# A change to a kernel

A Trainium2 kernel in raw Bass. Each change is traced through the code before it is run; then its result is given, and at the end why.

## The inputs

From the reference program:

~~~python
D_MODEL = 1024
BATCH = 1
SEQ = 512
DEPTH = 2
CHUNK = 64
Q_BLOCK = 128
D_RNN = 1024
N_RNN_BLOCKS = 8
RNN_BLOCK = D_RNN // N_RNN_BLOCKS
CONV_WIDTH = 4
LRU_C = 8.0
N_HEADS = 16
HEAD_DIM = 64
D_ATTN = N_HEADS * HEAD_DIM
D_FF = 2816
EPS = 1e-6
N_BRANCH = 2
OFF_LRU_X = 0
OFF_LRU_G = OFF_LRU_X + D_RNN
OFF_Q = OFF_LRU_G + D_RNN
OFF_K = OFF_Q + D_ATTN
OFF_V = OFF_K + D_ATTN
OFF_F = OFF_V + D_ATTN
OFF_GATE = OFF_F + N_HEADS
D_IN = OFF_GATE + N_BRANCH * D_MODEL
DEPTH_2 = 1
MEM_LEN = 256
NEG_INF = -1e30
CONV_WIDTH_2 = 512
CONV_KERNEL = 31
NSA_HEADS = 8
NSA_WIDTH = NSA_HEADS * HEAD_DIM
NSA_KV_GROUPS = 2
HEADS_PER_GROUP = NSA_HEADS // NSA_KV_GROUPS
KV_WIDTH = NSA_KV_GROUPS * HEAD_DIM
MIX_WIDTH = CONV_WIDTH_2 + NSA_WIDTH
ROT_DIM = HEAD_DIM // 4
ROPE_THETA = 500000.0
CMP_BLOCK = 32
CMP_STRIDE = 16
CMP_HIDDEN = 128
SEL_BLOCK = 64
N_SELECT = 16
N_LOCAL_SEL = 2
FORCED_SCORE = 1e9
WINDOW = 512
WIN_Q_BLOCK = 128
SEL_Q_CHUNK = 32
MEM_HEADS = 4
def setup_inputs(seed=0):
    out = dict(first_inputs(seed))
    for name, value in second_inputs(seed + 1).items():
        if name != "x":
            out[name + "_2"] = value
    return out
def setup_inputs(seed=0):
    import zlib
    import numpy as np
    out = dict(_drawn_inputs(seed))
    spreads = {}
    factors = {'g_ffn1': 4.264,
     'g_mix': 4.881,
     'b_gate': 8.0,
     'b_a': 8.0,
     'b_x': 8.0,
     'g_q': 8.0,
     'g_k': 8.0,
     'g_ffn2': 5.128,
     'mix_norm_g_2': 7.314,
     'conv_dw_b_2': 4.234,
     'conv_ln_g_2': 7.425,
     'conv_ln_b_2': 8.0,
     'cmp_pos_2': 8.0,
     'cmp_b1_2': 8.0,
     'cmp_b2_2': 8.0,
     'mem_q_norm_g_2': 8.0,
     'mem_kv_norm_g_2': 8.0,
     'peer_norm_g_2': 8.0,
     'peer_w_q_2': 4.932,
     'peer_sub_keys_2': 4.938,
     'peer_u_2': 5.479,
     'peer_v_2': 4.963,
     'final_norm_g_2': 2.819}
    for name, (base, spread) in spreads.items():
        noise = np.random.default_rng([zlib.crc32(name.encode()), seed]).standard_normal(out[name].shape)
        drawn = base * np.exp(spread * noise) if base else spread * noise
        out[name] = __import__('jax').numpy.asarray(drawn.astype(out[name].dtype))
    for name, factor in factors.items():
        out[name] = (out[name] * factor).astype(out[name].dtype)
    return out
~~~

## The kernel

This version passes the check below. Parts that the changes do not touch are left out, as marked.

~~~python
import numpy as np
import concourse.bass as bass
from concourse import mybir
from contextlib import ExitStack
F32 = mybir.dt.float32
F32R = mybir.dt.float32r
U32 = mybir.dt.uint32
I32 = mybir.dt.int32
ACT = mybir.ActivationFunctionType
ALU = mybir.AluOpType
AX = mybir.AxisListType
P = 128
D = 1024
S = 512
DC = D // P
# ... lines 16 to 18 left out
HEADS = 16
# ... lines 20 to 24 left out
PRM = {}
for _n, _w in (("g_ffn1", 8), ("g_mix", 8), ("g_ffn2", 8), ("b_gate", 16), ("conv_w", 32), ("conv_b", 8),
               ("b_a", 8), ("b_x", 8), ("lam", 8), ("b_f", 1), ("g_q", 1), ("g_k", 1)):
    PRM[_n] = (sum(w for _, w in PRM.values()), _w)
NPRM = sum(w for _, w in PRM.values())
LAYER_TILES = (("up", 22), ("down", 11), ("v", 1), ("lx", 4), ("lg", 1), ("wax", 1), ("lg", 3), ("lru", 8), ("f", 1),
               ("v", 3), ("qk", 8), ("attn", 8), ("wo", 4), ("up", 22), ("down", 11))
# ... lines 32 to 39 stand in the diff
        self.t, self.n, self.ph = 0, 0, 0
    def enter_layer(self, layer):
        self.base_q, self.base_n, self.base_ph = layer * (TL // 2), layer * PN_LAYER, layer * PHASES_LAYER
        self.t, self.n, self.ph = 0, 0, 0
    def leave_layers(self):
        assert (self.t, self.n, self.ph) == (TL, PN_LAYER, PHASES_LAYER), (self.t, self.n, self.ph)
        self.enter_layer(LAYERS)
class Tile:
    def __init__(self, cur, i, j, pairs):
        self.i, self.j = i, j
        self.k = i * 2 + j
        self.p = (cur.t + j) % 2
        self.t = cur.base_q * 2 + i * 2 + (cur.t + j)
        self.loads = cur.base_q + i + (cur.t + j) // 2
        self.next_p = 1 - self.p
        self.next_loads = cur.base_q + i + (cur.t + j + 1) // 2
        self.n = cur.base_n + i * (2 * pairs) + (cur.n + pairs * j)
        self.b = 2 * ((cur.n + pairs * j) % 2)
def one_tile(cur):
    tile = Tile(cur, 0, 0, 1)
    cur.t += 1
    cur.n += 1
    return tile
def tiles(eng, cur, count, pairs=1):
    half = count // 2
    if half > 1:
        with eng.Fori(0, half) as i:
            for j in (0, 1):
                yield Tile(cur, i, j, pairs)
    elif half:
        for j in (0, 1):
            yield Tile(cur, 0, j, pairs)
    if count % 2:
        yield Tile(cur, 0, count - 1, pairs)
    cur.t += count
    cur.n += count * pairs
# ... lines 76 to 80 left out
    def sem(self, name):
        if name not in self.sems:
            self.sems[name] = self.stack.enter_context(self.nc.semaphore(name))
        return self.sems[name]
def phase_end(c, eng, cur):
    eng.drain().then_inc(c.sem("phase_done"), 1)
    cur.ph += 1
    eng.wait_ge(c.sem("phase_done"), cur.base_ph * 3 + 3 * cur.ph)
    carry_wait(c, eng)
def carry_wait(c, eng):
    eng.sem_inc(c.sem("wait_carried"), 1)
def sp_weight_loads(c, sp, stream, first, count, between):
# ... lines 93 to 96 left out
    half = count // 2
# ... lines 98 to 109 left out
def act_split(c, act, t, p, loads):
    act.wait_ge(c.sem(f"w_loaded{p}"), loads * 16 + 16)
    act.wait_ge(c.sem("tile_done"), t + 1)
    for half in range(2):
        cols = slice(half * TILE // 2, (half + 1) * TILE // 2)
        c.nc.scalar.activation(c.WH[p][:, cols], c.RAW[p][:, cols], ACT.Copy).then_inc(c.sem("w_hi"), 1)
def dve_split(c, dve, t, p):
    for half in range(2):
# ... lines 118 to 121 left out
def act_next(c, act, tile):
    act_split(c, act, tile.t + 1, tile.next_p, tile.next_loads)
def dve_next(c, dve, tile):
    dve_split(c, dve, tile.t + 1, tile.next_p)
def pe_half(c, pe, t, half):
    pe.wait_ge(c.sem("w_split"), t * 2 + (half + 1))
def mm3(c, out, wh, wl, xh, xl, start, stop):
    c.nc.tensor.matmul(out, wh, xh, start=start, stop=False)
    c.nc.tensor.matmul(out, wh, xl, start=False, stop=False)
    return c.nc.tensor.matmul(out, wl, xh, start=False, stop=stop)
def pe_pair_tile(c, pe, tile, XH, XL, width=S):
    pe_half(c, pe, tile.t, 0)
    pe.wait_ge(c.sem("ps_done"), tile.n + 1)
    WH = c.WH[tile.p][:, :].rearrange("p (k m c) -> p k m c", k=DC, m=2)
    WL = c.WL[tile.p][:, :].rearrange("p (k m c) -> p k m c", k=DC, m=2)
    for k in range(DC):
        if k == DC // 2:
            pe_half(c, pe, tile.t, 1)
        for m in range(2):
            last = mm3(c, c.PB[:, tile.b + m, :width], WH[:, k, m, :], WL[:, k, m, :],
                       XH[:, k, :width], XL[:, k, :width], k == 0, k == DC - 1)
    last.then_inc(c.sem("tile_done"), 1)
# ... lines 144 to 148 left out
def act_raw(c, act, v, N, X, g, XH, chunks=range(DC), width=S, fresh=True):
# ... lines 150 to 154 left out
def dve_raw(c, dve, v, X, g, XH, XL, chunks=range(DC), width=S):
# ... lines 156 to 159 left out
            .then_inc(c.sem("xn_lo"), 1)
# ... lines 161 to 164 left out
        last = c.nc.gpsimd.tensor_tensor(N.SQ[:, 0, :width], N.SQ[:, 0, :width], N.SQ[:, k, :width], ALU.add)
# ... lines 166 to 168 left out
def pe_sum(c, pe, v, N, width=S, tokens=False):
    pe.wait_ge(c.sem("sq_sum"), v + 1)
    if tokens:
        for tb in range(width // P):
            c.nc.tensor.matmul(c.PB[:, 5, tb:tb + 1], N.SQ[:, 0, tb * P:tb * P + P], c.ONES[:, 0:1],
                               start=True, stop=True)
    c.nc.tensor.matmul(c.PB[:, 4, :width], c.ONES[:, :], N.SQ[:, 0, :width], start=True, stop=True)\
        .then_inc(c.sem("norm_sum"), 1)
# ... lines 177 to 190 left out
def act_chase(c, act, w, N, free, between=None):
    for k in range(DC):
        act.wait_ge(c.sem("nx_ready"), w * DC + (k + 1))
        free(k)
        c.nc.scalar.activation(c.XH[:, k, :], N.SQ[:, k, :], ACT.Copy).then_inc(c.sem("nx_hi"), 1)
        if k == 3 and between:
            between()
def dve_chase(c, dve, w, N, g, between=None):
    V = c.nc.vector
    def low(k):
        dve.wait_ge(c.sem("nx_hi"), w * DC + (k + 1))
        V.tensor_tensor(c.XL[:, k, :], N.SQ[:, k, :], c.XH[:, k, :].bitcast(F32), ALU.subtract)\
            .then_inc(c.sem("nx_lo"), 1)
    for k in range(DC):
        V.scalar_tensor_tensor(out=N.SQ[:, k, :], in0=c.X[:, k, :], scalar=g(k), in1=N.RB[:, :],
                               op0=ALU.mult, op1=ALU.mult).then_inc(c.sem("nx_ready"), 1)
# ... lines 207 to 212 left out
def pe_first_tile(c, pe, tile, lo, base, XH, XL, width=S, middle=None):
    pe_half(c, pe, tile.t, 0)
    pe.wait_ge(c.sem("ps_done"), tile.n + 1)
    WH = c.WH[tile.p][:, :].rearrange("p (k m c) -> p k m c", k=DC, m=2)
    WL = c.WL[tile.p][:, :].rearrange("p (k m c) -> p k m c", k=DC, m=2)
    for k in range(DC):
        pe.wait_ge(c.sem(lo), base + (k + 1))
        if k == DC // 2:
            pe_half(c, pe, tile.t, 1)
        for m in range(2):
            last = mm3(c, c.PB[:, tile.b + m, :width], WH[:, k, m, :], WL[:, k, m, :],
                       XH[:, k, :width], XL[:, k, :width], k == 0, k == DC - 1)
        if k == DC - 1:
            last.then_inc(c.sem("tile_done"), 1)
        if k == 2 and middle:
            middle()
def pe_raw_tokens(c, pe, cur, v, w, N):
    tile = one_tile(cur)
    pe_half(c, pe, tile.t, 0)
    pe.wait_ge(c.sem("ps_done"), tile.n + 1)
    pe.wait_ge(c.sem("x_new"), x_stage(v) * DC + DC)
    WH = c.WH[tile.p][:, :].rearrange("p (k c) -> p k c", k=DC)
    WL = c.WL[tile.p][:, :].rearrange("p (k c) -> p k c", k=DC)
    for k in range(DC):
        pe.wait_ge(c.sem("xn_lo"), v * DC + (k + 1))
# ... lines 238 to 243 left out
        last.then_inc(c.sem("chunk_used" if k < DC - 1 else "tile_done"), 1)
        if k == 2:
            pe_sum(c, pe, v, N, tokens=True)
def act_raw_tokens(c, act, tile, u, OUT):
    act.wait_ge(c.sem("tile_done"), tile.t + 3)
    act.wait_ge(c.sem("tok_ready"), u + 1)
    for tb, bank in enumerate((tile.b, tile.b + 1, 6, 7)):
        last = c.nc.scalar.activation(OUT[:, tb, :], c.PB[:, bank, :256], ACT.Copy, scale=c.RT[:, tb:tb + 1])
    last.then_inc(c.sem("ps_done"), 1)
def act_mix_head(c, act, cur, v, w, N, OUT):
# ... lines 254 to 256 left out
    def free(k):
        if k < DC - 1:
            act.wait_ge(c.sem("chunk_used"), w * (DC - 1) + (k + 1))
        else:
            act.wait_ge(c.sem("tile_done"), tile.t + 3)
# ... lines 262 to 267 left out
def up_tiles(eng, cur):
    yield one_tile(cur)
    for tile in tiles(eng, cur, FC - 1):
        tile.k = tile.k + 1
        yield tile
# ... lines 273 to 279 stand in the diff
    late = 2 * ((cur.n - 1) % 2)
    early = 2 - late
    for tile, k0 in down_tiles(pe, cur):
        WH = c.WH[tile.p][:, :].rearrange("p (k m c) -> p k m c", k=2, m=DC)
        WL = c.WL[tile.p][:, :].rearrange("p (k m c) -> p k m c", k=2, m=DC)
        pe.wait_ge(c.sem("h_lo"), f * FC + (tile.k * 2 + 2))
        def part(m, kk):
# ... lines 287 to 289 left out
        if k0 == FC // 2 - 1:
            pe_half(c, pe, tile.t, 1)
            for m in range(DC):
                part(m, 0)
                part(m, 1).then_inc(c.sem("x_part" if m < DC - 1 else "tile_done"), 1)
# ... lines 295 to 302 left out
                        pe.wait_ge(c.sem("ps_done"), end + 1)
# ... lines 304 to 306 left out
                        pe.wait_ge(c.sem("ps_done"), end + 2)
# ... lines 308 to 310 left out
        last.then_inc(c.sem("tile_done"), 1)
# ... lines 312 to 325 left out
def act_ffn(c, act, cur, f, v, first_down=None):
    N = c.NORM_FFN
    for tile in up_tiles(act, cur):
# ... lines 329 to 335 left out
        c.nc.scalar.activation(c.HH[:, tile.k, :], c.PROD[:, s, :], ACT.Copy).then_inc(c.sem("h_hi"), 1)
# ... lines 337 to 340 left out
def dve_ffn(c, dve, cur, f, v, first_down=None, low=None):
    V = c.nc.vector
    N = c.NORM_FFN
    for tile in up_tiles(dve, cur):
# ... lines 345 to 348 left out
        dve.wait_ge(c.sem("tile_done"), tile.t + 3)
        V.tensor_tensor(c.PB[:, 6 + s, :], c.PB[:, tile.b, :], N.RB[:, :], ALU.mult).then_inc(c.sem("up_scaled"), 1)
        V.tensor_tensor(c.PROD[:, s, :], c.PB[:, tile.b + 1, :], N.RB[:, :], ALU.mult).then_inc(c.sem("ps_done"), 1)
# ... lines 352 to 355 left out
        V.tensor_tensor(c.HL[:, tile.k, :], c.PROD[:, s, :], c.HH[:, tile.k, :].bitcast(F32),
                        ALU.subtract).then_inc(c.sem("h_lo"), 1)
# ... lines 358 to 365 left out
            dve.wait_ge(c.sem("tile_done"), tile.t + 3)
        xs = c.X[:, m, :]
        V.scalar_tensor_tensor(out=xs, in0=c.PB[:, m, :], scalar=0.5, in1=xs,
                               op0=ALU.mult, op1=ALU.add).then_inc(c.sem("x_new"), 1)
# ... lines 370 to 376 left out
def pe_lru(c, pe, cur, l):
# ... lines 378 to 382 left out
    for tile in tiles(pe, cur, 1, 0):
        pe_half(c, pe, tile.t, 1)
        WH = c.WH[tile.p][:, :].rearrange("p (g k c) -> p g k c", g=2, k=DC)
        WL = c.WL[tile.p][:, :].rearrange("p (g k c) -> p g k c", g=2, k=DC)
# ... lines 387 to 389 left out
            pe.wait_ge(c.sem("ps_done"), n + 1)
# ... lines 391 to 395 left out
        last.then_inc(c.sem("tile_done"), 1)
# ... lines 397 to 400 left out
def act_lru(c, act, cur, l):
    A = c.nc.scalar
    base = l * DC
    def gelu(tile, at):
        act.wait_ge(c.sem("tile_done"), tile.t + 3)
        act.wait_ge(c.sem("ps_done"), tile.n + 2)
        A.activation(c.LG[:, at:at + 2, :], c.PB[:, tile.b:tile.b + 2, :], ACT.Gelu_apprx_tanh)\
            .then_inc(c.sem("ps_done"), 1)
    def decay(k):
# ... lines 410 to 414 left out
        A.activation(c.AA[:, k, :], c.AA[:, k, :], ACT.Exp, scale=c.SPN[:, l, k:k + 1]).then_inc(c.sem("decay"), 1)
# ... lines 416 to 422 left out
    for k in range(4):
# ... lines 424 to 427 left out
        A.activation(c.YH[:, k * 2:k * 2 + 2, :], c.XR[:, k * 2:k * 2 + 2, :], ACT.Copy).then_inc(c.sem("conv_hi"), 1)
# ... lines 429 to 431 left out
    for tile in tiles(act, cur, 1, 0):
        act_next(c, act, tile)
        for k, n, b in wax_pairs(cur):
            if k < DC - 1:
                act.wait_ge(c.sem("gates_full"), l * (DC - 1) + k + 1)
            else:
                act.wait_ge(c.sem("tile_done"), tile.t + 3)
# ... lines 439 to 444 left out
                .then_inc(c.sem("ps_done"), 1)
# ... lines 446 to 454 left out
    for j in range(2):
        tile = one_tile(cur)
        act_next(c, act, tile)
        if j == 0:
            root(DC - 1)
# ... lines 460 to 473 stand in the diff
    base = l * DC
    w, b = PRM["conv_w"][0], PRM["conv_b"][0]
    at = PRM["g_mix"][0]
    dve_mix_head(c, dve, cur, l * 3 + 1, l, c.NORM_MIX, lambda k: c.PR[:, l, at + k:at + k + 1])
    for t in range(4):
# ... lines 479 to 482 left out
            dve.wait_ge(c.sem("ps_done"), tile.n + 2)
        dve.wait_ge(c.sem("tile_done"), tile.t + 3)
# ... lines 485 to 499 left out
        last.then_inc(c.sem("ps_done"), 1)
# ... lines 501 to 510 left out
            dve.wait_ge(c.sem("ps_done"), n + 3)
# ... lines 512 to 514 left out
    def one_less(k):
        dve.wait_ge(c.sem("decay"), base + k + 1)
        V.scalar_tensor_tensor(out=c.ZX[:, k, :], in0=c.ZX[:, k, :], scalar=1.0, in1=c.PB[:, 6 + k % 2, :],
                               op0=ALU.add, op1=ALU.mult).then_inc(c.sem("one_less"), 1)
# ... lines 519 to 523 left out
    def low(k):
        dve.wait_ge(c.sem("y_hi"), base + k + 1)
        return V.tensor_tensor(c.YL[:, k, :], c.PB[:, 6 + k % 2, :], c.YH[:, k, :].bitcast(F32), ALU.subtract)
# ... lines 527 to 534 left out
    for j in range(2):
# ... lines 536 to 540 left out
            dve.wait_ge(c.sem("ps_done"), lg.n + 3)
        for k in ((0, 1, 2, 3, 4, 5), (6, 7))[j]:
            V.tensor_tensor(c.PB[:, 6 + k % 2, :], c.ZX[:, k, :], c.LG[:, k, :], ALU.mult).then_inc(c.sem("lru_y"), 1)
            if k:
# ... lines 545 to 629 stand in the diff
def act_residual(c, act, cur, half_way=None):
    for j in range(4):
        act_next(c, act, one_tile(cur))
        if j == 1 and half_way:
            half_way()
def dve_residual(c, dve, cur, low=None, half_way=None):
    for j in range(4):
        tile = one_tile(cur)
        dve_next(c, dve, tile)
        dve.wait_ge(c.sem("tile_done"), tile.t + 3)
        xs = c.X[:, j * 2:j * 2 + 2, :]
        c.nc.vector.tensor_tensor(xs, xs, c.PB[:, tile.b:tile.b + 2, :], ALU.add).then_inc(c.sem("ps_done"), 1)
# ... lines 642 to 654 left out
def pe_steps(c, pe, st):
# ... lines 656 to 659 left out
    def turn(j):
        pe.wait_ge(c.sem("p_ready"), st.count + (j + 3))
        pe.wait_ge(c.sem("pt_copied"), st.count + (j + 1))
        for kb, w in blocks(st.steps[j]["nk"]):
            last = c.nc.tensor.transpose(c.PB[:w, 4 + j % 2, kb * P:kb * P + P],
                                         st.PM[:, j % 2, kb * P:kb * P + w], c.IDENT[:, :])
        last.then_inc(c.sem("pt_ready"), 1)
    def product(j):
        step = st.steps[j]
        pe.wait_ge(c.sem("pt_copied"), st.count + (j + 3))
        if step["nk"] <= 32:
            carry_wait(c, pe)
# ... lines 672 to 705 left out
def act_steps(c, act, st):
    for j, step in enumerate(st.steps):
# ... lines 708 to 710 left out
        c.nc.scalar.activation(st.PM[:, j % 2, :nk], c.PB[:, 6 + j % 2, :nk], ACT.Exp,
                               bias=c.NM[:, j % 2:j % 2 + 1], scale=1.0, accum_out=st.SUM[:, st.sums[j]:st.sums[j] + 1])\
            .then_inc(c.sem("p_ready"), 1)
PAIRS = HEADS // 2
JS = [(hh, qb) for hh in range(2) for qb in range(QB)]
def pe_values(c, pe, cur, count, XH, XL, tokens=S):
    for tile in tiles(pe, cur, count):
        pe_token_tile(c, pe, tile, XH, XL, tokens)
def pe_token_tile(c, pe, tile, XH, XL, tokens=S):
    pe_half(c, pe, tile.t, 0)
    pe.wait_ge(c.sem("ps_done"), tile.n + 1)
    WH = c.WH[tile.p][:, :].rearrange("p (k c) -> p k c", k=DC)
    WL = c.WL[tile.p][:, :].rearrange("p (k c) -> p k c", k=DC)
# ... lines 724 to 730 left out
    last.then_inc(c.sem("tile_done"), 1)
# ... lines 732 to 735 left out
        act.wait_ge(c.sem("tile_done"), tile.t + 3)
# ... lines 737 to 739 left out
        last.then_inc(c.sem("ps_done"), 1)
def pe_forget(c, pe, cur):
    for tile in tiles(pe, cur, 1, 2):
        pe_half(c, pe, tile.t, 1)
        pe.wait_ge(c.sem("ps_done"), tile.n + 1)
        WH = c.WH[tile.p][:, :DC * P].rearrange("p (k c) -> p k c", k=DC)
        WL = c.WL[tile.p][:, :DC * P].rearrange("p (k c) -> p k c", k=DC)
# ... lines 747 to 749 left out
        last.then_inc(c.sem("tile_done"), 1)
# ... lines 751 to 754 left out
    V = c.nc.vector
# ... lines 756 to 764 left out
    V = c.nc.vector
# ... lines 766 to 768 left out
        V.scalar_tensor_tensor(out=q, in0=q, scalar=1.0 / m, in1=z2, op0=ALU.add, op1=ALU.mult)
        dve.drain()
    V.scalar_tensor_tensor(out=q, in0=q, scalar=1.0, in1=z, op0=ALU.add, op1=ALU.mult)
# ... lines 772 to 777 left out
def dve_forget(c, dve, cur, l):
    V = c.nc.vector
    F = c.FW
    for tile in tiles(dve, cur, 1, 2):
        dve_next(c, dve, tile)
        dve.wait_ge(c.sem("tile_done"), tile.t + 3)
        col = PRM["b_f"][0]
        V.tensor_scalar(F[:, 0, :], c.PB[:, tile.b, :], c.PR[:, l, col:col + 1], None, ALU.add)\
            .then_inc(c.sem("ps_done"), 2)
# ... lines 787 to 796 left out
    V.scalar_tensor_tensor(out=F[:, 0, :], in0=F[:, 4, :], scalar=-2.0, in1=F[:, 0, :], op0=ALU.mult, op1=ALU.add)
# ... lines 798 to 809 left out
def pe_attention(c, pe, cur, l):
    pe_forget(c, pe, cur)
    pe_values(c, pe, cur, 3, c.XH, c.XL)
    def head_sums(i, b):
        pe.wait_ge(c.sem("qk_sq"), l * PAIRS + i + 1)
# ... lines 815 to 817 left out
    def attend(i, b, n):
        pe.wait_ge(c.sem("qk_ready"), l * PAIRS + i + 1)
        def step(hh, qb):
            def scores(S):
                nk = P * qb + P
                c.nc.tensor.matmul(S[:, :nk], c.QZ[hh][:, qb * P:qb * P + P], c.KZ[hh][:, :nk],
                                   start=True, stop=False)
                return c.nc.tensor.matmul(S[:, nk - P:nk], c.IDR[:, :], c.CAUSALR[:, :], start=False, stop=True)
            return {"nk": P * qb + P, "scores": scores,
                    "values": lambda kb: c.V[:, kb, bass.ds(i * P + hh * HD, HD)],
                    "out": c.PB[:, b, qb * P + hh * HD:qb * P + hh * HD + HD]}
        pe_steps(c, pe, Steps((l * PAIRS + i) * 8, [step(*x) for x in JS], (c.PM, c.PT, c.SUM)))
    def turn(i, b):
        pe.wait_ge(c.sem("o_ready"), l * PAIRS + i + 1)
        for qb in range(QB):
            last = c.nc.tensor.transpose(c.PB[:, b + 1, qb * P:qb * P + P], c.OQ[:, qb, :], c.IDENT[:, :])
# ... lines 834 to 842 stand in the diff
        elif kind == "act":
            act_next(c, eng, tile)
        else:
            dve_next(c, eng, tile)
        if tile_work:
            tile_work(tile)
    def step(i, before, tile):
        project(tile)
        attend(i, before.b, before.n)
        outputs(i, before.b)
        norm(i + 1, tile.b)
    first = Tile(cur, 0, 0, 1)
    project(first)
    norm(0, first.b)
    with eng.Fori(0, PAIRS // 2 - 1) as i:
# ... lines 858 to 868 stand in the diff
    act_forget(c, act, cur, l)
    act_values(c, act, cur)
    base = l * PAIRS
    def squares(tile):
        act.wait_ge(c.sem("tile_done"), tile.t + 3)
        c.nc.scalar.activation(c.SQ2[:, :, :], c.PB[:, tile.b:tile.b + 2, :], ACT.Square).then_inc(c.sem("qk_sq"), 1)
    def roots(i, b):
        act.wait_ge(c.sem("qk_sum"), base + i + 1)
        c.nc.scalar.activation(c.RS2[:, :, :], c.PB[:, 6:8, :], ACT.Sqrt, bias=c.EPSC[:, 0:1], scale=1.0 / HD)\
            .then_inc(c.sem("qk_root"), 1)
    def attend(i, b, n):
        act_steps(c, act, Steps((base + i) * 8, [{"nk": P * qb + P} for hh, qb in JS], (c.PM, c.PT, c.SUM),
                                [qb * 2 + hh for hh, qb in JS]))
# ... lines 882 to 889 stand in the diff
    dve_next(c, dve, one_tile(cur))
    base = l * PAIRS
    def norm(i, b):
        dve.wait_ge(c.sem("qk_root"), base + i + 1)
        V.reciprocal(c.RS2[:, :, :], c.RS2[:, :, :])
        dve.drain()
        for hh in range(2):
            own, other = slice(hh * HD, hh * HD + HD), slice(HD - hh * HD, P - hh * HD)
            V.scalar_tensor_tensor(out=c.QZ[hh][own, :], in0=c.PB[own, b, :], scalar=c.GQ8[own, l, 0:1],
                                   in1=c.RS2[own, 0, :], op0=ALU.mult, op1=ALU.mult)
            col = PRM["g_k"][0]
            V.scalar_tensor_tensor(out=c.KZ[hh][own, :], in0=c.PB[own, b + 1, :], scalar=c.PR[own, l, col:col + 1],
                                   in1=c.RS2[own, 1, :], op0=ALU.mult, op1=ALU.mult)
            last = V.tensor_scalar(c.QZ[hh][other, :], c.CQ[other, :], c.HMASK[other, bass.ds(i * 2 + hh, 1)], None,
                                   ALU.mult)
        last.then_inc(c.sem("qk_ready"), 1)
    def attend(i, b, n):
        dve_steps(c, dve, Steps((base + i) * 8, [{"nk": P * qb + P} for hh, qb in JS], (c.PM, c.PT, c.SUM)))
        V.reciprocal(c.SUM[:, 0:8], c.SUM[:, 0:8])
        dve.drain()
        dve.wait_ge(c.sem("pv_done"), (base + i) * 8 + 10)
        V.tensor_tensor(c.OQ[:, :, :].rearrange("p q (h d) -> p (q h) d", h=2),
                        c.PB[:, b, :].rearrange("p (e d) -> p e d", d=HD),
                        c.SUM[:, 0:8].unsqueeze(2).to_broadcast([P, 8, HD]), ALU.mult).then_inc(c.sem("o_ready"), 1)
    def outputs(i, b):
# ... lines 915 to 922 stand in the diff
NCONST = sum(w for _, w in CONSTS.values())
def constants():
    t = np.zeros((P, NCONST), np.float32)
    def put(name, a):
        at, w = CONSTS[name]
# ... lines 928 to 935 left out
def allocate(c):
    c.PB = c.stack.enter_context(c.nc.psum_tensor("PB", [P, 8, S], F32))
    c.X = c.sb("X", [P, DC, S])
    c.XH, c.XL = c.sb("XH", [P, DC, S], F32R), c.sb("XL", [P, DC, S], F32R)
    c.RAW = [c.sb(f"RAW{i}", [P, TILE]) for i in range(2)]
    c.WH = [c.sb(f"WH{i}", [P, TILE], F32R) for i in range(2)]
    c.WL = [c.sb(f"WL{i}", [P, TILE], F32R) for i in range(2)]
    c.PR = c.sb("PR", [P, LAYERS, NPRM])
# ... lines 944 to 958 left out
    with ExitStack() as s:
        c.HH, c.HL = c.sb("HH", [P, FC, S], F32R, s), c.sb("HL", [P, FC, S], F32R, s)
        c.SIL, c.PROD = c.sb("SIL", [P, 2, S], F32, s), c.sb("PROD", [P, 2, S], F32, s)
        c.NORM_FFN = Norm(c.SQ, c.RS, c.sb("RBF", [P, S], F32, s))
    with ExitStack() as y:
# ... lines 964 to 970 stand in the diff
        with ExitStack() as s:
            c.SG2 = c.sb("SG2", [P, 4, S], F32, s)
            c.MH, c.ML = c.sb("MH", [P, DC, S], F32R, s), c.sb("ML", [P, DC, S], F32R, s)
        with ExitStack() as s:
            c.V = c.sb("V", [P, QB, D], F32, s)
# ... lines 976 to 984 left out
def sp_setup(c, sp, d):
    sp.dma_start(c.PR[:, :, :], d["params"]).then_inc(c.sem("params_loaded"), 16)
# ... lines 987 to 993 left out
    for name in ("tile_done", "ps_done", "p_ready", "pt_copied", "pv_done", "pt_ready", "gm_full", "gm_copied",
                 "picked", "top_done", "turn_copied"):
# ... lines 996 to 1001 left out
def prm(c, name):
    at, w = PRM[name]
# ... lines 1004 to 1007 left out
def act_decay_setup(c, act, l):
# ... lines 1009 to 1012 left out
    c.nc.scalar.activation(c.CAUSALR[:, :], c.CAUSAL[:, :], ACT.Copy).then_inc(c.sem("mask_hi"), 1)
# ... lines 1014 to 1019 left out
def dve_decay_setup(c, dve, l):
    V = c.nc.vector
    L = c.LW
    at, w = PRM["lam"]
# ... lines 1024 to 1031 left out
    V.scalar_tensor_tensor(out=L[:, 0, :], in0=L[:, 4, :], scalar=2.0, in1=L[:, 0, :], op0=ALU.mult, op1=ALU.add)
# ... lines 1033 to 1036 left out
    at, w = PRM["g_q"]
    V.tensor_scalar(c.GQ8[:, l, :], c.PR[:, l, at:at + w], HD ** -0.5, None, ALU.mult)
    dve.drain().then_inc(c.sem("decay_ready"), 1)
def layer_gain(c, l, name):
    at = PRM[name][0]
    return lambda k: c.PR[:, l, at + k:at + k + 1]
def pe_layer(c, pe, cur, l):
    pe_ffn(c, pe, cur, l * 2, l * 3)
# ... lines 1045 to 1052 stand in the diff
    act_ffn(c, act, cur, l * 2, l * 3, lambda: act_decay_setup(c, act, l))
# ... lines 1054 to 1060 stand in the diff
def dve_layer(c, dve, cur, l):
    dve_raw(c, dve, l * 3, c.X, layer_gain(c, l, "g_ffn1"), c.XH, c.XL)
    dve_ffn(c, dve, cur, l * 2, l * 3, lambda: dve_decay_setup(c, dve, l),
# ... lines 1064 to 1070 stand in the diff
def pool_layer(c, pool, l):
    pool_sum(c, pool, l * 3, c.NORM_FFN)
    pool_sum(c, pool, l * 3 + 1, c.NORM_MIX)
    pool_sum(c, pool, l * 3 + 2, c.NORM_FFN)
# ... lines 1075 to 1105 left out
def constants2():
    t = np.zeros((P, NCONST2), np.float32)
    def put(name, a):
        at, w = CONSTS2[name]
        t[:, at:at + w] = a
    rot_dim = HD // 4
    half = rot_dim // 2
# ... lines 1113 to 1128 left out
def p2(c, name, a=0, n=None):
    at, w = PRM2[name]
    return c.PR2[:, at + a:at + (w if n is None else a + n)]
def c2(c, name):
    at, w = CONSTS2[name]
# ... lines 1134 to 1215 left out
def pe_gate_tile(c, pe, tile):
    pe_half(c, pe, tile.t, 1)
    pe.wait_ge(c.sem("ps_done"), tile.n + 1)
    WH = c.WH[tile.p][:, :DC * 24].rearrange("p (k c) -> p k c", k=DC)
    WL = c.WL[tile.p][:, :DC * 24].rearrange("p (k c) -> p k c", k=DC)
# ... lines 1221 to 1224 left out
    last.then_inc(c.sem("tile_done"), 1)
def pe_proj2(c, pe, cur):
# ... lines 1227 to 1245 left out
    for kv in range(2):
        for half in range(2):
# ... lines 1248 to 1251 left out
                pe.wait_ge(c.sem("ps_done"), cur.base_n + cur.n + kv + 1)
            WH = c.WH[tile.p][:, :].rearrange("p (r c) -> p r c", r=16)
# ... lines 1254 to 1260 left out
            last.then_inc(c.sem("tile_done"), 1)
# ... lines 1262 to 1283 left out
        last = c.nc.tensor.matmul(c.PB[:N_CMP, 7, P + g * HD:P + g * HD + HD], c.HDN[:, 1, g, :N_CMP], p2(c, "cmp_w2v"),
                                  start=True, stop=True)
# ... lines 1286 to 1295 left out
        act.wait_ge(c.sem("tile_done"), tile.t + 3)
        act.wait_ge(c.sem("ps_done"), tile.n + 1)
# ... lines 1298 to 1300 left out
        act.wait_ge(c.sem("tile_done"), tile.t + 3)
        act.wait_ge(c.sem("ps_done"), tile.n + 2)
        A.activation(c.QRAW[:, tile.k * 2:tile.k * 2 + 2, :], c.PB[:, tile.b:tile.b + 2, :], ACT.Copy,
                     scale=HD ** -0.5).then_inc(c.sem("ps_done"), 1)
# ... lines 1305 to 1309 left out
        act.wait_ge(c.sem("tile_done"), tile.t + 3)
        A.activation(c.KVC[:, :, :S], c.PB[:, tile.b:tile.b + 2, :], ACT.Copy).then_inc(c.sem("ps_done"), 1)
# ... lines 1312 to 1317 left out
            act.wait_ge(c.sem("tile_done"), tile.t + 3)
            A.activation(c.T2[:, 2 * n:2 * n + 2, :], c.PB[:, tile.b:tile.b + 2, :], ACT.Copy)\
                .then_inc(c.sem("ps_done"), 1)
# ... lines 1321 to 1323 left out
        act.wait_ge(c.sem("tile_done"), tile.t + 3)
        A.activation(c.GT[:, :, :], c.PB[:, tile.b, :QB * 24].rearrange("p (t c) -> p t c", t=QB), ACT.Sigmoid)\
            .then_inc(c.sem("ps_done"), 1)
    for kv in range(2):
        for half in range(2):
# ... lines 1329 to 1331 left out
        act.wait_ge(c.sem("tile_done"), tile.t + 3)
        b = 2 * ((cur.n + kv) % 2)
        A.activation(c.HT[:N_WIN, kv, :, :], c.PB[:N_WIN, b:b + 2, :P], ACT.Copy).then_inc(c.sem("ps_done"), 1)
# ... lines 1335 to 1357 left out
    V = c.nc.vector
# ... lines 1359 to 1370 left out
    for part in (PI2_A, PI2_B, PI2_C):
        V.scalar_tensor_tensor(out=T[:, 0, :], in0=T[:, 1, :], scalar=-part, in1=T[:, 0, :], op0=ALU.mult, op1=ALU.add)
# ... lines 1373 to 1382 left out
    V = c.nc.vector
# ... lines 1384 to 1411 left out
            .then_inc(c.sem("ps_done"), 1)
# ... lines 1413 to 1452 left out
        V.scalar_tensor_tensor(out=c.YC[:, k, :], in0=c.PB[:, 4, :], scalar=-1.0 / 512, in1=c.YC[:, k, :],
                               op0=ALU.mult, op1=ALU.add)
# ... lines 1455 to 1469 left out
        V.scalar_tensor_tensor(out=c.YC[:, k, :], in0=c.YC[:, k, :], scalar=c.PR2[:, g:g + 1], in1=c.SGB[:, 0, :],
                               op0=ALU.mult, op1=ALU.mult)
# ... lines 1472 to 1474 left out
        last = V.tensor_scalar(c.YC[:, k, :], c.YC[:, k, :], c.PR2[:, b:b + 1], None, ALU.add)
# ... lines 1476 to 1493 left out
        def step(br, hh, qb):
            nk = nsa_nk(br, qb)
            Q = (c.QZC if br == 0 else c.QZR)[hh]
            K = (c.KC, c.KS, c.KW)[br]
            def scores(SB):
                c.nc.tensor.matmul(SB[:, :nk], Q[:, qb * P:qb * P + P], K[:, g, :nk], start=True, stop=False)
                if br == 0:
                    return c.nc.tensor.matmul(SB[:, :32], c.IDENT[:, :], c2(c, "cmask")[:, qb * 32:qb * 32 + 32],
                                              start=False, stop=True)
                return c.nc.tensor.matmul(SB[:, nk - P:nk], c.IDR[:, :], c.CAUSALR[:, :], start=False, stop=True)
            def values(kb):
                if br == 0:
                    return c.VC[:32, g, :]
                return c.VSW[:, kb, bass.ds(g * HD + (br - 1) * P, HD)]
            return {"nk": nk, "scores": scores, "values": values,
                    "out": c.PB[:, br, qb * P + hh * HD:qb * P + hh * HD + HD]}
# ... lines 1510 to 1524 left out
    V = c.nc.vector
# ... lines 1526 to 1566 left out
def pe_mem_kv(c, pe, cur):
    N = c.NORM_MEM
    pe_first_tile(c, pe, one_tile(cur), "xn_lo", (V2 + 1) * DC, c.XHM, c.XLM, MEM,
                  lambda: pe_sum(c, pe, V2 + 1, N, MEM, True))
# ... lines 1571 to 1578 left out
def act_mem_kv(c, act, cur):
    N = c.NORM_MEM
# ... lines 1581 to 1594 left out
def dve_mem_kv(c, dve, cur):
    N = c.NORM_MEM
# ... lines 1597 to 1615 left out
        def step(qb):
            def scores(SB):
                for k in range(2):
                    last = c.nc.tensor.matmul(SB[:, :MEM], c.MQS[:, k, qb * P:qb * P + P],
                                              c.MK[:, bass.ds(h * 2 + k, 1), :].rearrange("p a b -> p (a b)"),
                                              start=k == 0, stop=k == 1)
                return last
            return {"nk": MEM, "scores": scores, "values": lambda kb: c.MV[:, kb, bass.ds(h * MHD, MHD)],
                    "out": c.PB[:, qb // 2, (qb % 2) * MHD:(qb % 2) * MHD + MHD]}
# ... lines 1625 to 1761 left out
def dve_choose(c, dve, cur):
# ... lines 1763 to 1797 left out
    G = c.RGT[:, :, :].rearrange("p t (h k) -> p (t h) k", h=PH)
# ... lines 1799 to 1813 left out
def pool_choose(c, pool):
    G = c.nc.gpsimd
# ... lines 1816 to 1890 left out
def pool_gates(c, pool):
    G = c.nc.gpsimd
# ... lines 1893 to 2143 left out
def by_chunks(w, chunks):
    k = w.shape[0] // P
    return np.stack([w[:, a:a + P].reshape(k, P, P) for a in chunks], 2).transpose(1, 0, 2, 3).reshape(P, -1)
# ... lines 2147 to 2152 left out
OFF_LX, OFF_LG, OFF_Q, OFF_K, OFF_V, OFF_F, OFF_GATE = 0, 1024, 2048, 3072, 4096, 5120, 5136
def layer_tiles(a, l):
    w_in = a["w_in"][l]
    def ffn(n):
        up, down = a[f"w_up{n}"][l], a[f"w_down{n}"][l]
        return ([by_chunks(up, (j * P, F_FF + j * P)) for j in range(FC)]
# ... lines 2159 to 2172 stand in the diff
        f4[:, r:r + HEADS] = f
    wax = np.stack([a["w_a"][l], a["w_x"][l]]).transpose(2, 0, 1, 3).reshape(P, -1)
    value = [by_columns(w_in, OFF_V + j * 256) for j in range(4)]
    out = ffn(1) + value[:1]
    out += [by_chunks(w_in, (OFF_LX + j * 256, OFF_LX + j * 256 + P)) for j in range(4)]
# ... lines 2178 to 2200 left out
def second_tiles(a):
    w = a["w_in_2"][0]
    A, B, Q, KC_, VC_, KS_, VS_, KW_, VW_, G = np.cumsum([0, 512, 512, 512, 128, 128, 128, 128, 128, 128])
# ... lines 2204 to 2210 left out
    gates = w[:, G:G + 24].reshape(D, 4, 2, 3).transpose(0, 1, 3, 2).reshape(D, 24)
# ... lines 2212 to 2270 left out
~~~

## The check

Each version is built for the chip and then run in the instruction-level simulator with its race detector on. The run must end, and the outputs must be finite and agree with the reference within bounds. A version can fail by a data race, a semaphore race, a deadlock, NaN or inf, wrong values, a read of memory that it has not written, or a refusal by the build. The simulator fills memory that was never written with NaN and refuses most reads of bytes that still belong to an earlier tile.

## Change 1, to the kernel above

~~~diff
--- before.py
+++ after.py
@@ -32,8 +32,8 @@
 TL = sum(n for _, n in LAYER_TILES)
 TL_PAD = TL % 2
 TL += TL_PAD
-PN_LAYER = 22 + 1 + 4 + 4 + 8 + 8 + 3 + 2 + 8 + 8 + 4 + 22
-PHASES_LAYER = 3
+PN_LAYER = 22 + 1 + 4 + 4 + 8 + 8 + 3 + 2 + 8 + 7 + 4 + 22
+PHASES_LAYER = 1
 class Cursor:
     def __init__(self):
         self.base_q, self.base_n, self.base_ph = 0, 0, 0
@@ -273,7 +273,8 @@
 def pe_ffn(c, pe, cur, f, v):
     first = one_tile(cur)
     pe.wait_ge(c.sem("x_new"), x_stage(v) * DC + (first.b + 2))
-    pe_first_tile(c, pe, first, "xn_lo", v * DC, c.XH, c.XL, middle=lambda: pe_sum(c, pe, v, c.NORM_FFN))
+    pe_first_tile(c, pe, first, "xn_lo", v * DC, c.XH, c.XL)
+    pe_sum(c, pe, v, c.NORM_FFN)
     for tile in tiles(pe, cur, FC - 1):
         pe_pair_tile(c, pe, tile, c.XH, c.XL)
     end = cur.base_n + cur.n
@@ -460,14 +461,13 @@
         for k in ((0, 1, 2, 3, 4, 5), (6, 7))[j]:
             act.wait_ge(c.sem("lru_y"), base + k + 1)
             A.activation(c.YH[:, k, :], c.PB[:, 6 + k % 2, :], ACT.Copy).then_inc(c.sem("y_hi"), 1)
-        act_gate(c, act, tile, l, 0, j, j * 2)
-    for j in range(2):
-        act_next(c, act, one_tile(cur))
-    for j in range(4):
+        act_gate(c, act, tile, l, 0, j)
+    for j in (2, 3):
         tile = one_tile(cur)
         act_next(c, act, tile)
-        if j < 2:
-            act_gate(c, act, tile, l, 0, j, 4 + j * 2)
+        act_gate(c, act, tile, l, 0, j)
+    for j in range(4):
+        act_next(c, act, one_tile(cur))
     phase_end(c, act, cur)
 def dve_lru(c, dve, cur, l):
     V = c.nc.vector
@@ -545,85 +545,102 @@
                 low(k - 1)
                 dve.drain()
     low(DC - 1).then_inc(c.sem("y_lo"), 1)
-    for half in range(2):
-        for j in range(4):
-            if half or j >= 2:
-                tile = one_tile(cur)
-                dve_next(c, dve, tile)
-                if j >= 2:
-                    dve_gated_output(c, dve, tile, 0, j, half * 4 + (j - 2) * 2)
+    for j in (2, 3):
+        dve_next(c, dve, one_tile(cur))
+    for j in range(4):
+        tile = one_tile(cur)
+        dve_next(c, dve, tile)
+        dve_gated_output(c, dve, tile, 0, j)
     phase_end(c, dve, cur)
-def four_tiles(cur, i):
+OWN_BANK = 4
+def own_bank_tile(cur):
+    tile = Tile(cur, 0, 0, 0)
+    cur.t += 1
+    return tile
+def pe_gated_lru(c, pe, cur, l):
+    for tile in tiles(pe, cur, 4):
+        pe_pair_tile(c, pe, tile, c.XH, c.XL)
+    pe.wait_ge(c.sem("y_lo"), l + 1)
+    carry_wait(c, pe)
+    for tile in tiles(pe, cur, 4):
+        pe_pair_tile(c, pe, tile, c.YH, c.YL)
+    phase_end(c, pe, cur)
+def pe_gated(c, pe, cur, l):
+    for tile in tiles(pe, cur, 2):
+        pe_pair_tile(c, pe, tile, c.XH, c.XL)
+    for tile in tiles(pe, cur, 4):
+        pe_pair_tile(c, pe, tile, c.YH, c.YL)
+    tile = one_tile(cur)
+    pe_half(c, pe, tile.t, 0)
+    pe.wait_ge(c.sem("ps_done"), tile.n + 1)
+    WH = c.WH[tile.p][:, :].rearrange("p (k m c) -> p k m c", k=DC, m=2)
+    WL = c.WL[tile.p][:, :].rearrange("p (k m c) -> p k m c", k=DC, m=2)
+    for k in range(DC):
+        if k % 2 == 0:
+            pe.wait_ge(c.sem("mix_lo"), l * 4 + (k // 2 + 1))
+        if k == DC // 2:
+            pe_half(c, pe, tile.t, 1)
+        for m in range(2):
+            last = mm3(c, c.PB[:, tile.b + m, :], WH[:, k, m, :], WL[:, k, m, :], c.MH[:, k, :], c.ML[:, k, :],
+                       k == 0, k == DC - 1)
+    last.then_inc(c.sem("tile_done"), 1)
+    for tile in tiles(pe, cur, 3):
+        pe_pair_tile(c, pe, tile, c.MH, c.ML)
+def gate_home(c, j):
+    at = (2 * j + 6) % DC
+    return c.SG[:, at:at + 2, :]
+def act_sigmoid(c, act, t, b, l, branch, j):
+    act.wait_ge(c.sem("tile_done"), t + 3)
+    for m in range(2):
+        at = PRM["b_gate"][0] + branch * DC + j * 2 + m
+        last = c.nc.scalar.activation(gate_home(c, j)[:, m, :], c.PB[:, b + m, :], ACT.Sigmoid,
+                                      bias=c.PR[:, l, at:at + 1])
+    return last
+def act_gate(c, act, tile, l, branch, j):
+    act.wait_ge(c.sem("ps_done"), tile.n + 2)
+    act_sigmoid(c, act, tile.t, tile.b, l, branch, j).then_inc(c.sem("ps_done"), 1)
+def act_gated(c, act, cur, l, first):
+    act_next(c, act, own_bank_tile(cur))
+    act.wait_ge(c.sem("ps_done"), first.n + 2)
+    act_sigmoid(c, act, first.t + 1, OWN_BANK, l, 1, 1).then_inc(c.sem("ps_done"), 1)
+    for j in (2, 3):
+        tile = one_tile(cur)
+        act_next(c, act, tile)
+        act_gate(c, act, tile, l, 1, j)
     for j in range(4):
-        yield j, Tile(cur, i * 2, j, 1)
-def pe_gated_lru(c, pe, cur, l):
-    with pe.Fori(0, 2) as i:
-        for j, tile in four_tiles(cur, i):
-            if j < 2:
-                pe_pair_tile(c, pe, tile, c.XH, c.XL)
-            else:
-                pe.wait_ge(c.sem("y_lo"), l + 1)
-                pe_pair_tile(c, pe, tile, c.YH, c.YL)
-    cur.t += 8
-    cur.n += 8
-    phase_end(c, pe, cur)
-def pe_gated(c, pe, cur):
-    for i in range(2):
-        for j, tile in four_tiles(cur, i):
-            if j >= 2:
-                pe_pair_tile(c, pe, tile, c.YH, c.YL)
-            elif i or j:
-                pe_pair_tile(c, pe, tile, c.XH, c.XL)
-    cur.t += 8
-    cur.n += 8
-    phase_end(c, pe, cur)
-def act_gate(c, act, tile, l, branch, j, chunk):
-    act.wait_ge(c.sem("tile_done"), tile.t + 3)
-    act.wait_ge(c.sem("ps_done"), tile.n + 2)
-    for m in range(2):
-        at = chunk + (PRM["b_gate"][0] + branch * DC + m)
-        last = c.nc.scalar.activation(c.SG[:, j * 2 + m, :], c.PB[:, tile.b + m, :], ACT.Sigmoid,
-                                      bias=c.PR[:, l, bass.ds(at, 1)])
-    last.then_inc(c.sem("ps_done"), 1)
-def act_gated(c, act, cur, l):
-    with act.Fori(0, 2) as i:
-        for j, tile in four_tiles(cur, i):
-            act_next(c, act, tile)
-            if j < 2:
-                act_gate(c, act, tile, l, 1, j, i * 4 + j * 2)
-    cur.t += 8
-    cur.n += 8
-    for k in range(0, DC, 4):
-        act.wait_ge(c.sem("mix_out"), l * 2 + (k // 4 + 1))
-        c.nc.scalar.activation(c.MH[:, k:k + 4, :], c.M[:, k:k + 4, :], ACT.Copy).then_inc(c.sem("mix_hi"), 1)
-    phase_end(c, act, cur)
-def dve_gated_output(c, dve, tile, branch, j, chunk):
+        act_next(c, act, one_tile(cur))
+        act.wait_ge(c.sem("mix_out"), l * 4 + (j + 1))
+        c.nc.scalar.activation(c.MH[:, j * 2:j * 2 + 2, :], c.M[:, j * 2:j * 2 + 2, :], ACT.Copy)\
+            .then_inc(c.sem("mix_hi"), 1)
+def dve_gated_output(c, dve, tile, branch, j):
     V = c.nc.vector
     dve.wait_ge(c.sem("ps_done"), tile.n + 2)
     dve.wait_ge(c.sem("tile_done"), tile.t + 3)
-    M = c.M[:, bass.ds(chunk, 2), :]
-    gate = c.SG[:, (j - 2) * 2:(j - 2) * 2 + 2, :]
+    M = c.M[:, j * 2:j * 2 + 2, :]
     if branch == 0:
-        V.tensor_tensor(M, c.PB[:, tile.b:tile.b + 2, :], gate, ALU.mult).then_inc(c.sem("ps_done"), 1)
+        V.tensor_tensor(M, c.PB[:, tile.b:tile.b + 2, :], gate_home(c, j), ALU.mult).then_inc(c.sem("ps_done"), 1)
     else:
-        part = c.SG2[:, (j - 2) * 2:(j - 2) * 2 + 2, :]
-        V.tensor_tensor(part, c.PB[:, tile.b:tile.b + 2, :], gate, ALU.mult).then_inc(c.sem("ps_done"), 1)
+        part = c.SG2[:, (j % 2) * 2:(j % 2) * 2 + 2, :]
+        V.tensor_tensor(part, c.PB[:, tile.b:tile.b + 2, :], gate_home(c, j), ALU.mult).then_inc(c.sem("ps_done"), 1)
         dve.drain()
-        V.tensor_tensor(M, M, part, ALU.add)
+        V.tensor_tensor(M, M, part, ALU.add).then_inc(c.sem("mix_out"), 1)
 def dve_gated(c, dve, cur, l):
-    with dve.Fori(0, 2) as i:
-        for j, tile in four_tiles(cur, i):
-            dve_next(c, dve, tile)
-            if j >= 2:
-                dve_gated_output(c, dve, tile, 1, j, i * 4 + (j - 2) * 2)
-        dve.drain().then_inc(c.sem("mix_out"), 1)
-    cur.t += 8
-    cur.n += 8
-    for k in range(0, DC, 4):
-        dve.wait_ge(c.sem("mix_hi"), l * 2 + (k // 4 + 1))
-        c.nc.vector.tensor_tensor(c.ML[:, k:k + 4, :], c.M[:, k:k + 4, :], c.MH[:, k:k + 4, :].bitcast(F32),
-                                  ALU.subtract)
-    phase_end(c, dve, cur)
+    def low(j):
+        dve.wait_ge(c.sem("mix_hi"), l * 4 + (j + 1))
+        c.nc.vector.tensor_tensor(c.ML[:, j * 2:j * 2 + 2, :], c.M[:, j * 2:j * 2 + 2, :],
+                                  c.MH[:, j * 2:j * 2 + 2, :].bitcast(F32), ALU.subtract).then_inc(c.sem("mix_lo"), 1)
+    one_tile(cur)
+    dve_next(c, dve, own_bank_tile(cur))
+    for j in (2, 3):
+        dve_next(c, dve, one_tile(cur))
+    for j in range(4):
+        tile = one_tile(cur)
+        dve_next(c, dve, tile)
+        dve_gated_output(c, dve, tile, 1, j)
+        if j:
+            low(j - 1)
+        dve.drain()
+    low(3)
 def pe_residual(c, pe, cur, YH, YL):
     for tile in tiles(pe, cur, 4):
         pe_pair_tile(c, pe, tile, YH, YL)
@@ -834,9 +851,24 @@
         last.then_inc(c.sem("ot_ready"), 1)
     def gate_tile():
         pe_pair_tile(c, pe, Tile(cur, 0, PAIRS, 1), c.XH, c.XL)
-    pair_schedule(c, pe, cur, "pe", head_sums, attend, turn, last_work=gate_tile)
-    phase_end(c, pe, cur)
-def pair_schedule(c, eng, cur, kind, norm, attend, outputs, tile_work=None, last_work=None):
+    def last_turn(i, b):
+        t = Tile(cur, 0, PAIRS + 1, 0)
+        WH = c.WH[t.p][:, :].rearrange("p (k m c) -> p k m c", k=DC, m=2)
+        WL = c.WL[t.p][:, :].rearrange("p (k m c) -> p k m c", k=DC, m=2)
+        for k in range(DC):
+            if k in (0, DC // 2):
+                pe_half(c, pe, t.t, k // (DC // 2))
+            if k == DC // 2:
+                turn(i, b)
+            for m in range(2):
+                last = mm3(c, c.PB[:, OWN_BANK + m, :], WH[:, k, m, :], WL[:, k, m, :], c.XH[:, k, :], c.XL[:, k, :],
+                           k == 0, k == DC - 1)
+        last.then_inc(c.sem("tile_done"), 1)
+    pair_schedule(c, pe, cur, "pe", head_sums, attend, turn, last_work=gate_tile, last_outputs=last_turn)
+    one_tile(cur)
+    own_bank_tile(cur)
+def pair_schedule(c, eng, cur, kind, norm, attend, outputs, tile_work=None, last_work=None, last_split=None,
+                  last_outputs=None):
     def project(tile):
         if kind == "pe":
             pe_pair_tile(c, eng, tile, c.XH, c.XL)
@@ -858,11 +890,16 @@
         for j in (1, 2):
             step(i * 2 + (j - 1), Tile(cur, i, j - 1, 1), Tile(cur, i, j, 1))
     tile, before = Tile(cur, 0, PAIRS - 1, 1), Tile(cur, 0, PAIRS - 2, 1)
-    step(PAIRS - 2, before, tile)
+    project(tile)
+    attend(PAIRS - 2, before.b, before.n)
+    outputs(PAIRS - 2, before.b)
+    if last_split:
+        last_split(Tile(cur, 0, PAIRS, 1))
+    norm(PAIRS - 1, tile.b)
     if last_work:
         last_work()
     attend(PAIRS - 1, tile.b, tile.n)
-    outputs(PAIRS - 1, tile.b)
+    (last_outputs or outputs)(PAIRS - 1, tile.b)
     cur.t += PAIRS
     cur.n += PAIRS
 def act_attention(c, act, cur, l):
@@ -882,8 +919,14 @@
     def outputs(i, b):
         act.wait_ge(c.sem("ot_ready"), base + i + 1)
         c.nc.scalar.activation(c.YH[:, i, :], c.PB[:, b + 1, :], ACT.Copy).then_inc(c.sem("ot_hi"), 1)
-    pair_schedule(c, act, cur, "act", roots, attend, outputs, squares)
-    phase_end(c, act, cur)
+    first_gate = Tile(cur, 0, PAIRS, 1)
+    def last_outputs(i, b):
+        act_sigmoid(c, act, first_gate.t, first_gate.b, l, 1, 0)
+        outputs(i, b)
+    pair_schedule(c, act, cur, "act", roots, attend, outputs, squares,
+                  last_split=lambda tile: act_next(c, act, tile), last_outputs=last_outputs)
+    one_tile(cur)
+    act_gated(c, act, cur, l, first_gate)
 def dve_attention(c, dve, cur, l):
     V = c.nc.vector
     dve_forget(c, dve, cur, l)
@@ -915,8 +958,8 @@
         dve.wait_ge(c.sem("ot_hi"), base + i + 1)
         V.tensor_tensor(c.YL[:, i, :], c.PB[:, b + 1, :], c.YH[:, i, :].bitcast(F32), ALU.subtract)\
             .then_inc(c.sem("ps_done"), 1)
-    pair_schedule(c, dve, cur, "dve", norm, attend, outputs)
-    phase_end(c, dve, cur)
+    pair_schedule(c, dve, cur, "dve", norm, attend, outputs, last_split=lambda tile: dve_next(c, dve, tile))
+    dve_gated(c, dve, cur, l)
 CONSTS = {}
 for _n, _w in (("ident", 128), ("ones", 128), ("ones_head", 128), ("causal", 128), ("head_mask", 16)):
     CONSTS[_n] = (sum(w for _, w in CONSTS.values()), _w)
@@ -964,7 +1007,7 @@
         c.YH, c.YL = c.sb("YH", [P, DC, S], F32R, y), c.sb("YL", [P, DC, S], F32R, y)
         with ExitStack() as s:
             c.ZX, c.XR, c.LG, c.AA = (c.sb(n, [P, DC, S], F32, s) for n in ("ZX", "XR", "LG", "AA"))
-            c.SG = c.AA[:, 0:4, :]
+            c.SG = c.AA
             c.VT = c.sb("VT", [P, QB, 256], F32, s)
             c.NORM_MIX = Norm(c.SQ, c.RS, c.sb("RBX", [P, S], F32, s))
         c.M = c.sb("M", [P, DC, S], F32, y)
@@ -1045,8 +1088,7 @@
     pe_lru(c, pe, cur, l)
     pe.wait_ge(c.sem("mask_hi"), l + 1)
     pe_attention(c, pe, cur, l)
-    pe_gated(c, pe, cur)
-    pe_residual(c, pe, cur, c.MH, c.ML)
+    pe_gated(c, pe, cur, l)
     pe_ffn(c, pe, cur, l * 2 + 1, l * 3 + 2)
 def act_layer(c, act, cur, l):
     act_raw(c, act, l * 3, c.NORM_FFN, c.X, layer_gain(c, l, "g_ffn1"), c.XH)
@@ -1054,7 +1096,6 @@
     act_raw(c, act, l * 3 + 1, c.NORM_MIX, c.X, layer_gain(c, l, "g_mix"), c.XH)
     act_lru(c, act, cur, l)
     act_attention(c, act, cur, l)
-    act_gated(c, act, cur, l)
     act_residual(c, act, cur)
     act_raw(c, act, l * 3 + 2, c.NORM_FFN, c.X, layer_gain(c, l, "g_ffn2"), c.XH)
     act_ffn(c, act, cur, l * 2 + 1, l * 3 + 2)
@@ -1064,7 +1105,6 @@
             lambda ks: dve_raw(c, dve, l * 3 + 1, c.X, layer_gain(c, l, "g_mix"), c.XH, c.XL, ks))
     dve_lru(c, dve, cur, l)
     dve_attention(c, dve, cur, l)
-    dve_gated(c, dve, cur, l)
     dve_residual(c, dve, cur,
                  lambda ks: dve_raw(c, dve, l * 3 + 2, c.X, layer_gain(c, l, "g_ffn2"), c.XH, c.XL, ks))
     dve_ffn(c, dve, cur, l * 2 + 1, l * 3 + 2)
@@ -2159,14 +2199,9 @@
                 + [down[i * 256:i * 256 + 256].reshape(2, P, D).transpose(1, 0, 2).reshape(P, -1)
                    for i in range(FC // 2)])
     def gated(branch, w):
-        out = []
-        for half in (0, 2):
-            for j in (half, half + 1):
-                g = OFF_GATE + branch * D + j * 256
-                out.append(by_chunks(w_in, (g, g + P)))
-            for j in (half, half + 1):
-                out.append(by_chunks(w, (j * 256, j * 256 + P)))
-        return out
+        gates = [OFF_GATE + branch * D + j * 256 for j in range(4)]
+        return ([by_chunks(w_in, (g, g + P)) for g in gates]
+                + [by_chunks(w, (j * 256, j * 256 + P)) for j in range(4)])
     f = w_in[:, OFF_F:OFF_F + HEADS]
     f4 = np.zeros((D, P), f.dtype)
     for r in (0, 32, 64, 96):
~~~

### Trace

1. The hunks in order.
- Constants: `PN_LAYER` loses one (8 → 7), `PHASES_LAYER` goes 3 → 1.
- `pe_ffn`: `pe_sum` (bank 4, `norm_sum`) moves from after k=2 to after the first tile.
- `act_lru`, `dve_lru`: four gate tiles, then four output tiles.
- New gate code: `own_bank_tile`, `pe_gated` (now containing the residual matmuls), `gate_home`, `act_sigmoid`, `act_gated`, `dve_gated`, semaphore `mix_lo`, four counts per layer for `mix_out` and `mix_hi`.
- Attention: `last_turn` writes banks 4 and 5, `last_split`, `last_outputs`; `phase_end` is gone after attention and after the gates.
- `c.SG = c.AA`, eight chunks instead of four.
- Layers: `pe_residual` call removed, `act_gated` and `dve_gated` called inside attention.
- Host: `gated` orders four gate tiles, then four weight tiles.

2. Tile counts. "attn" has 8. On PE: gate 0 (`one_tile`), own-bank gate 1, two gates, four outputs make 8; then 1 + 3 `MH` tiles match "wo" 4. On ACT: gate 0, own, 2, 4, then residual 4. On DVE: the same. Pair counts are 1+0+2+4 = 7, matching the constant. `ps_done` increments are ACT 1 (after gate 1), ACT 2, DVE 4, also 7. The one `phase_end` left per layer is in LRU, matching `PHASES_LAYER = 1`. The host order gives gates 0–3, then outputs 0–3, the order in which tiles are consumed.

3. The layer total of the terms is now 93, an odd number, and `Tile.b` uses `cur.n` without `base_n`. Do two consecutive tiles then share banks? Layer 0 ends with up tile n=92 on banks 0,1, and layer 1 starts on banks 0,1. Between them the down tiles use all eight banks, and the new layer's first tile waits `x_stage(v) * DC + (first.b + 2)`, so with b=0 chunks 0 and 1 have been evacuated. Bank pair 2 and bank 4 need more of `x_new`: the first tile waits for every `xn_lo` chunk, which derives from the updated X, and `pe_sum` now follows all eight.

4. Inside layer 0, ffn2 starts at n = 60+7+4 = 71, hence b=2, after residual tiles on banks 2,0,2,0. Alternation holds. At the end cur.n=93 gives `late = 0`, `early = 2`, computed from `cur.n`. The order of the parts that use them is in left-out lines.

5. Does anything need `norm_sum` before the eighth `xn_lo`? The printed raw path depends on ACT `xn_hi` and DVE `xn_lo`; both engines run raw work before the FFN loops in `act_layer` and `dve_layer`. No cycle appears in the printed lines.

6. LRU. The gates use n0..n0+3. ACT gate 0 waits `ps_done` n0+2 and frees; PE gate 2 waits n0+3, that is, gate 0 freed. PE gate 3 needs gate 1 freed, after `lru_y` k=7. PE then waits `y_lo`. DVE signals `y_lo` before its j=2,3 splits; PE gate 2's weights come from DVE's j=1 split, before `y_lo`. No engine waits on a later action of its waiter.

7. `gate_home` for j=0..3 is AA chunks 6–7, 0–1, 2–3, 4–5. Gate 0 overwrites AA 6–7 after `lru_y` k=5. Have the scans of chunks 6 and 7 read AA by then? Those scan lines are left out; ACT runs `root(DC - 1)` before the copies. Gates 1–3 come after `lru_y` k=7, when every scan is done.

8. Overlay: ZX at 0 KiB of the region, XR 16, LG 32, AA 48–64. M takes 0–16, SG2 16–24, MH 24–40, ML 40–56. ML chunks 4–7 cover AA 0–3, which hold gates 1 and 2. `low(2)` writes ML 4–5 after output 3; gate 1 was read at output 1, with `dve.drain()` since. `low(3)` writes over gate 2, read at output 2. Gates 0 and 3 at 56–64 are outside ML.

9. Attention tail. Banks 4,5 were transpose banks. `product(j)` waits `pt_copied` at count+j+3, so after the last product all copies out have finished; `last_turn` may write them. `turn` writes `b + 1` of pair 7 after `o_ready`, outside banks 4 and 5. Groups m=0 and m=1 sit in separate banks, so interleaved `start` flags do not clear each other; the Trainium skill's PSUM page confines a clear to its bank.

10. Splits: `act_next` on gate 0 prepares the own tile and waits for pair tile 7, already projected. `act_next(own)` waits for gate 0. `last_turn`'s t and parity (PAIRS+1) agree with `own_bank_tile`.

11. With `phase_end` gone, what orders PE's reads of `YH`, `YL`? PE gate 2 has n = n0+9 and waits `ps_done` n0+10 where n0 is the first pair. From the initial 2 that is eight frees: the DVE `YL` instruction of pair 7 is the eighth, and it waited for `ot_hi`. ACT's free of gate 0 waits `first.n + 2`, so it cannot stand in for it. The removed barrier is replaced.

12. ACT reads gate 0 after `tile_done`, then gate 1 from banks 4,5; the increment sits on the later ACT instruction, and the skill's tensor-engine page gives ScalarE a strict FIFO. PE gate 3 (banks of gate 0) waits for that increment. Banks 4,5 are next written by `pe_sum`, far later.

13. Gate 0's write to AA 6–7 (60–64 KiB) starts when ACT has finished its last `Exp`, while PE and DVE still use PM, PT, SUM and OQ. V covers 16–32; the other allocations are left out. If the live ones reached 60–64 it would be a race. Gate 1 at 48–52 waits for the last `YL`, so it is safe.

14. `MH` overlaps V, but `mix_out` follows YH tiles that PE finished after attention. `mix_lo` counts l*4+1..4 are incremented by DVE in order and waited at k=0,2,4,6; DVE's `low` waits `mix_hi`, ACT waits `mix_out`. M is signalled on its add. Later writes over MH and ML come behind the PE tile that used them. Operands keep legal memories and equal shapes.

15. Forecast: no fault follows from the printed lines. The riskiest access is gate 0's early write to AA 6–7; the removed attention barrier is closed by PE's `ps_done` wait on gate 2. If something fails, a data race over those bytes comes first. The expected result is a pass.

Verdict before the run: it passes the check (chance of passing: 76 in 100).

### Result

The version passed the check. It also gave the right result on a Trainium2 chip.

## Why change 1 passed

A near version deadlocked:

~~~text
DeadlockException: Deadlock detected!
simulate(): machine quiescent with 42 timeline(s) still parked — deadlock:
  core 0 I-13333: parked on SemWait { wait: SyncWait { sync_type: semaphore, id: 218, ant_name: Some("ot_hi"), wait_mode: sem_ge_reg, wait_value: None, wait_reg: Some("DVE_tmp_12148") }, receive_overhead_ns: 7 }
  core 0 I-15250: parked on SemWait { wait: SyncWait { sync_type: semaphore, id: 110, ant_name: Some("w_split"), wait_mode: sem_ge_reg, wait_value: None, wait_reg: Some("SP_tmp_71") }, receive_overhead_ns: 0 }
[cut]
~~~

From that version to this one:

~~~diff
--- before.py
+++ after.py
@@ -630,5 +630,5 @@
         c.nc.vector.tensor_tensor(c.ML[:, j * 2:j * 2 + 2, :], c.M[:, j * 2:j * 2 + 2, :],
                                   c.MH[:, j * 2:j * 2 + 2, :].bitcast(F32), ALU.subtract).then_inc(c.sem("mix_lo"), 1)
-    dve_next(c, dve, one_tile(cur))
+    one_tile(cur)
     dve_next(c, dve, own_bank_tile(cur))
     for j in (2, 3):
@@ -868,5 +868,6 @@
     one_tile(cur)
     own_bank_tile(cur)
-def pair_schedule(c, eng, cur, kind, norm, attend, outputs, tile_work=None, last_work=None, last_outputs=None):
+def pair_schedule(c, eng, cur, kind, norm, attend, outputs, tile_work=None, last_work=None, last_split=None,
+                  last_outputs=None):
     def project(tile):
         if kind == "pe":
@@ -890,5 +891,10 @@
             step(i * 2 + (j - 1), Tile(cur, i, j - 1, 1), Tile(cur, i, j, 1))
     tile, before = Tile(cur, 0, PAIRS - 1, 1), Tile(cur, 0, PAIRS - 2, 1)
-    step(PAIRS - 2, before, tile)
+    project(tile)
+    attend(PAIRS - 2, before.b, before.n)
+    outputs(PAIRS - 2, before.b)
+    if last_split:
+        last_split(Tile(cur, 0, PAIRS, 1))
+    norm(PAIRS - 1, tile.b)
     if last_work:
         last_work()
@@ -919,5 +925,5 @@
         outputs(i, b)
     pair_schedule(c, act, cur, "act", roots, attend, outputs, squares,
-                  last_work=lambda: act_next(c, act, first_gate), last_outputs=last_outputs)
+                  last_split=lambda tile: act_next(c, act, tile), last_outputs=last_outputs)
     one_tile(cur)
     act_gated(c, act, cur, l, first_gate)
@@ -953,5 +959,5 @@
         V.tensor_tensor(c.YL[:, i, :], c.PB[:, b + 1, :], c.YH[:, i, :].bitcast(F32), ALU.subtract)\
             .then_inc(c.sem("ps_done"), 1)
-    pair_schedule(c, dve, cur, "dve", norm, attend, outputs)
+    pair_schedule(c, dve, cur, "dve", norm, attend, outputs, last_split=lambda tile: dve_next(c, dve, tile))
     dve_gated(c, dve, cur, l)
 CONSTS = {}
~~~

The easiest place to break is `last_turn`. PE calls `pe_half` there for both halves of the own-bank gate tile, the second just before `turn(i, b)`. So the last pair's `ot_ready` needs that tile's `w_split` first.

`ot_ready` leads to ACT's `ot_hi`, and DVE's `outputs` waits for `ot_hi`. DVE must therefore split the own-bank tile before its own `outputs(PAIRS - 1, ...)`. The passing version does this: `last_split(Tile(cur, 0, PAIRS, 1))` calls `dve_next` for gate 0, and this splits tile `tile.t + 1`, the own-bank tile. It runs before `norm(PAIRS - 1, tile.b)`. For gate 0 `dve_gated` then calls only `one_tile(cur)`, with no second split of the own-bank tile.

In the near version that split was `dve_next(c, dve, one_tile(cur))` in `dve_gated`, behind the `ot_hi` wait. PE would wait for DVE's split, ACT for PE's `ot_ready`, and DVE for `ot_hi`. The message names I-13333 parked on `ot_hi` with a DVE register, which fits. I-15250, on `w_split` with an SP register, is likely stalled behind the same missing split. The printed part shows no PE wait, so PE's place in the cycle comes from the code. The rule is code order: a split must precede any wait that depends on its user.

The trace in hindsight. The forecast was right, but the riskiest point was missed. Step 10 came nearest: it placed ACT's splits and checked parity, yet never asked where DVE splits the own-bank tile relative to its `ot_hi` wait. Steps 2, 8 and 11 carried most of the rest: seven `ps_done` increments, the AA and ML overlap, and the eight frees before PE's gate 2.

One detail is false: step 12 says that `pe_sum` next writes banks 4 and 5. The call in `pe_ffn` leaves `tokens` False and writes bank 4 alone, so bank 5 waits for the down tiles of step 3, which come later still. The conclusion of step 12 stands.

Steps 3, 5, 7 and 13 rested partly on left-out lines: the rest of the raw and sum path, the scans, and the allocations beside V. The pass settles, for the simulator, the doubts in steps 7 and 13 about AA chunks 6 and 7.

To carry over. When a tile's matmuls are moved ahead of an output step on one engine, check on each engine that prepares that tile's weights that the preparation comes before any wait which that output step satisfies.
